# A change to a kernel

A Trainium2 kernel in raw Bass. Each change is traced through the code before it is run; then its result is given, and at the end why.

## The inputs

From the reference program:

~~~python
D_MODEL = 1024
BATCH = 1
SEQ = 512
DEPTH = 1
CHUNK = 64
GMLP_BLOCK = 128
GMLP_WIDTH = D_MODEL
GMLP_GROUPS = 8
GMLP_GROUP_DIM = GMLP_WIDTH // GMLP_GROUPS
MLSTM_HEADS = 4
MLSTM_HEAD_DIM = 256
MLSTM_WIDTH = MLSTM_HEADS * MLSTM_HEAD_DIM
CONV_K = 4
FFN_DIM = 4 * D_MODEL
EPS = 1e-6
OFF_U = 0
OFF_V = OFF_U + GMLP_WIDTH
OFF_Q = OFF_V + GMLP_WIDTH
OFF_K = OFF_Q + MLSTM_WIDTH
OFF_MV = OFF_K + MLSTM_WIDTH
OFF_O = OFF_MV + MLSTM_WIDTH
OFF_I = OFF_O + MLSTM_WIDTH
OFF_F = OFF_I + MLSTM_HEADS
OFF_GA = OFF_F + MLSTM_HEADS
OFF_GB = OFF_GA + D_MODEL
IN_COLS = OFF_GB + D_MODEL
_first_inputs = first_inputs
_narrow_inputs = first_inputs
DEPTH_2 = 2
HEAD_DIM = 64
A_HEADS = 4
DILATED_PATTERNS = ((128, 1), (512, 4), (2048, 16))
WIN_BLOCK = 64
B_HEADS = 8
MLA_Q_LORA = 384
MLA_KV_LORA = 256
MLA_NOPE = 64
MLA_ROPE = 32
MLA_V = 64
ROPE_THETA = 10000.0
C_HEADS = 4
DIFF_QK = 32
DIFF_V = 64
D_FF = 2816
QUERY_BLOCK = 128
NEG_INF = -1e30
def setup_inputs(seed=0):
    out = dict(first_inputs(seed))
    for name, value in second_inputs(seed + 1).items():
        if name != "x":
            out[name + "_2"] = value
    return out
def setup_inputs(seed=0):
    import zlib
    import numpy as np
    out = dict(_drawn_inputs(seed))
    spreads = {}
    factors = {'conv_b': 6.487,
     'ffn1_norm_2': 8.0,
     'mix_norm_2': 8.0,
     'mla_q_norm_2': 8.0,
     'mla_w_uq_2': 5.788,
     'mla_kv_norm_2': 8.0,
     'diff_lambda_q1_2': 8.0,
     'diff_lambda_k1_2': 8.0,
     'diff_lambda_q2_2': 8.0,
     'diff_lambda_k2_2': 8.0,
     'diff_head_norm_2': 41.789,
     'ffn2_norm_2': 8.0,
     'final_norm_2': 8.061}
    for name, (base, spread) in spreads.items():
        noise = np.random.default_rng([zlib.crc32(name.encode()), seed]).standard_normal(out[name].shape)
        drawn = base * np.exp(spread * noise) if base else spread * noise
        out[name] = __import__('jax').numpy.asarray(drawn.astype(out[name].dtype))
    for name, factor in factors.items():
        out[name] = (out[name] * factor).astype(out[name].dtype)
    return out
~~~

## The kernel

This version passes the check below. Parts that the changes do not touch are left out, as marked.

~~~python
import math
from contextlib import ExitStack
import numpy as np
import concourse.bass as bass
from concourse import mybir
F32 = mybir.dt.float32
I32 = mybir.dt.int32
ACT = mybir.ActivationFunctionType
ALU = mybir.AluOpType
AX_X = mybir.AxisListType.X
P = 128
S = 512
ST = S // P
D = 1024
DT = D // P
EPS = 1e-6
TWO_PI = 2.0 * math.pi
HEADS = 4
HEAD_DIM = 256
VT = HEAD_DIM // P
GROUPS = 8
CONV_K = 4
# ... lines 23 to 26 left out
NOPE, ROPE = 64, 32
Q_TILES, KV_TILES = 3, 2
SCALE_A = 64.0**-0.5
SCALE_B = (NOPE + ROPE) ** -0.5
# ... lines 31 to 41 left out
ORDER_1 = (each("ada0", 8) + each("v", 4) + each("u", 4) + each("ga", 4)
           + [x for c in range(8) for x in (("qk", c), ("ada1", c))]
           + each("mv", 2) + each("ada2", 1) + each("mv", 2, 2) + each("ada2", 1, 1)
           + [x for c in range(4) for x in (("o", c), ("ada2", 2 + c))]
# ... lines 46 to 52 stand in the diff
LAYER_CHUNKS = sum(n for _, n in CHUNKS_2)
LAYER_TILES = sum(n for _, n in TILES_2)
assert LAYER_CHUNKS % RING == 0 and LAYER_TILES % BANKS == 0
SHAPES = {"u": (8, 16, 8, 8), "ga": (8, 16, 8, 8), "qk": (8, 16, 16, 8), "o": (8, 16, 8, 8),
          "gb": (8, 16, 8, 8), "out1": (8, 16, 8, 8),
# ... lines 58 to 62 left out
FF_HALF = FF_TILES // 2
FF_QUADS = [list(range(4 * n, 4 * n + 4)) for n in range(FF_HALF // 4)]
DOWN_PAIRS = DT // 2
# ... lines 66 to 69 left out
    for layer in range(LAYERS):
# ... lines 71 to 73 left out
    for name, layer, n, groups in phases:
# ... lines 75 to 89 left out
    at, found = 0, {}
# ... lines 91 to 97 left out
    found, counts, at = {}, {}, 0
# ... lines 99 to 110 left out
COL1 = starts(COLS_1, [])
# ... lines 112 to 115 left out
N_COLS = N_COLS_1 + LAYERS * N_COLS_2
IDENT, SWAP, ONES, MEAN256, HEAD_ONES = range(5)
N_CONSTS = 5
# ... lines 119 to 153 left out
Q_IN, KV_IN, PE_IN, QC_IN, KC_IN, QA_IN, KA_IN = 0, 3, 5, 6, 8, 10, 12
def build(nc: bass.Bass, A: dict, out: bass.AP):
    with ExitStack() as ctx:
# ... lines 157 to 159 left out
        def sem(name):
            if name not in names:
                names[name] = ctx.enter_context(nc.semaphore(name))
            return names[name]
        h = sb("h", [P, DT, S])
        xn = sb("xn", [P, DT, S])
        ring = sb("ring", [P, RING, SLOT_UNITS * UNIT])
        cols = sb("cols", [P, N_COLS])
        rs = sb("rs", [P, S])
        consts = sb("consts_sb", [P, N_CONSTS, P])
        stat = sb("stat", [P, 64])
        mod = sb("mod", [P, 48])
        arena = sb("arena", [P, 33792])
        ps = ctx.enter_context(nc.psum_tensor("ps", [P, 8, S], F32))
        ident, swap, ones = consts[:, IDENT, :], consts[:, SWAP, :], consts[:, ONES, :]
        def part(at, tiles, width=S):
            return arena[:, at:at + tiles * width].rearrange("p (t s) -> p t s", t=tiles)
        merged = part(0, 8)
        qf = part(4096, 8)
        kf = part(8192, 8)
        mv = part(12288, 4, D)
        so = part(16384, 8)
# ... lines 182 to 189 stand in the diff
        bs_row = part(13312, GROUPS, P)
        mix_base = part(14336, GROUPS, P)
        hid1 = part(0, FF_TILES)
        rows = arena[0:4, 26624:26624 + 8 * S].rearrange("p (t s) -> p t s", t=8)
        wif = arena[:, 0:DT * 36].rearrange("p (k m) -> p k m", k=DT)
        gate_b = sb("gate_b", [4, 2])
        gain_a = stat[:, 48:56]
        r_col = stat[:, 56:60]
        cact = stat[:, 0:8]
        gain1 = stat[:, 8:16]
# ... lines 200 to 205 stand in the diff
        bn_mv = sb("bn_mv", [P, ST, 2])
        hid2 = part(0, F_TILES)
        hid_t = arena[:, 11264:19712].rearrange("p (j q s) -> p j q s", j=3, q=F_HALF)
        xn_t = arena[:, 19712:23808].rearrange("p (j q s) -> p j q s", j=4, q=4)
        rq = arena[:, 23808:24320]
        square_of = part(27392, 2)
        gate_w = arena[:, 26624:27392].rearrange("p (b s) -> p b s", b=3)
        up_w = sb("up_w", [P, 1, S])
        hid1_t = arena[:, 16384:25600].rearrange("p (j q s) -> p j q s", j=3, q=12)
        xn1_t = [arena[:, at:at + 4 * HALF].rearrange("p (q s) -> p q s", q=4) for at in (25600, 27392, 28416)]
        sums = arena[:, 29696:33792].rearrange("p (c w) -> p c w", c=2)
# ... lines 217 to 250 left out
        def wait(eng, name, value):
            if not (isinstance(value, int) and value <= 0):
                eng.wait_ge(sem(name), value)
        def wait_chunk(pe, name, c, it=0, per_it=0, layer=0):
            slot, before = chunk(name, c, it, per_it, layer)
            pe.wait_ge(sem(f"landed{slot}"), 16 * before + 16)
        def wait_bank(pe, name, t, it=0, per_it=0, layer=0):
            b, before = bank(name, t, it, per_it, layer)
            wait(pe, f"evacuated{b}", before)
        def wait_evacuated(eng, name, t, it=0, per_it=0, layer=0):
            b, before = bank(name, t, it, per_it, layer)
            eng.wait_ge(sem(f"evacuated{b}"), before + 1)
        def evacuated_count(name, t, layer=0):
            b, before = bank(name, t, 0, 0, layer)
            return sem(f"evacuated{b}"), before + 1
        def evacuated(name, t):
            return sem(f"evacuated{TILE_AT[name, t] % BANKS}")
        def bank_ap(name, t):
            return ps[:, TILE_AT[name, t] % BANKS, :]
# ... lines 270 to 273 left out
        def steps(eng, total, per_body, body, peel=0):
            full = total // per_body
            for it in range(full):
                body(it, range(per_body))
            if total % per_body:
                body(full, range(total % per_body))
        def wait_tile(eng, name, u, it=0, layer=0):
            K, upc, total, per = SHAPES[name]
            it, u = it + u // per, u % per
            unit = u * K + K - 1
            if (unit + 1) % upc == 0:
                slot, before = chunk(name, unit // upc, it, per * K // upc, layer)
                eng.wait_ge(sem(f"used{slot}"), before + 1)
            else:
# ... lines 288 to 299 stand in the diff
                        if k == 0:
                            wait_bank(pe, name, u, it, per, layer)
                        if ready is not None and u == 0:
                            pe.wait_ge(*ready(k))
                        slot = chunk(name, unit // upc, it, per_chunks, layer)[0]
                        w = ring[:, slot, (unit % upc) * UNIT:(unit % upc + 1) * UNIT]
                        mm = nc.tensor.matmul(bank_ap(name, u), w, moving(k), start=(k == 0), stop=(k == K - 1))
                        if (unit + 1) % upc == 0:
                            mm.then_inc(sem(f"used{slot}"), 1)
# ... lines 309 to 315 stand in the diff
                wait_chunk(pe, name, 2 * half + c, layer=layer)
            for st in range(ST):
                wait_bank(pe, name, tile_base + st, layer=layer)
                for k in range(DT):
                    slot = chunk(name, 2 * half + k // 4, 0, 0, layer)[0]
                    w = ring[:, slot, (k % 4) * S:(k % 4 + 1) * S]
                    mm = nc.tensor.matmul(bank_ap(name, tile_base + st), xn[:, k, st * P:(st + 1) * P], w,
                                          start=(k == 0), stop=(k == DT - 1))
                    if st == ST - 1 and k % 4 == 3:
                        mm.then_inc(sem(f"used{slot}"), 1)
                    elif k == DT - 1:
                        mm.then_inc(sem(f"{name}_tile"), 1)
        def wait_token_tile(eng, name, half, st, layer=0, halves=2):
# ... lines 329 to 331 left out
            else:
                eng.wait_ge(sem(f"{name}_tile"), 3 * half + st + 1 + layer * 3 * halves)
# ... lines 334 to 337 left out
        def act_square(act, q, slot_buf, src, scale=1.0):
            wait(act, "sq_added", q - 1)
            nc.scalar.activation(slot_buf, src, ACT.Square, scale=scale).then_inc(sem("sq_made"), 1)
# ... lines 341 to 348 left out
        def pe_norm_sums(pe, last_square):
            pe.wait_ge(sem("sq_added"), last_square)
            for st in range(ST):
                mm = nc.tensor.matmul(ps[:, 7, st:st + 1], ssq[:, st * P:(st + 1) * P], ones[:, 0:1],
                                      start=True, stop=True)
            mm.then_inc(sem("nrm_sum"), 1)
# ... lines 355 to 357 left out
        def dve_norm(dve, n, width):
# ... lines 359 to 363 left out
            for st in range(ST):
                last = nc.vector.tensor_scalar(ssq[:, st * P:(st + 1) * P], ident, nrm[:, 2, st:st + 1], None,
# ... lines 366 to 378 left out
        def _(sp):
            def load_one(name, src, units, total, layer):
                for c in range(total):
                    slot, before = chunk(name, c, 0, 0, layer)
                    wait(sp, f"used{slot}", before)
                    nc.sync.dma_start(ring[:, slot, 0:units * UNIT], src[layer * total + c, :, :])\
                        .then_inc(sem(f"landed{slot}"), 16)
            def load_down(name, src, layer):
                for c in range(3 * DOWN_PAIRS):
                    slot, before = chunk(name, c, 0, 0, layer)
                    cols_c = 4 * len(DOWN_QUADS[c % 3]) * UNIT
                    wait(sp, f"used{slot}", before)
                    nc.sync.dma_start(ring[:, slot, 0:cols_c], src[layer * 3 * DOWN_PAIRS + c, :, 0:cols_c])\
                        .then_inc(sem(f"landed{slot}"), 16)
            for name, c in ORDER_1:
                slot, before = chunk(name, c, 0, 0, 0)
                wait(sp, f"used{slot}", before)
# ... lines 396 to 411 left out
        def _(pool):
            nc.gpsimd.dma_start(cols[:, :], A["cols"]).then_inc(sem("in_cols"), 16)
            nc.gpsimd.dma_start(consts[:, :, :], A["consts"]).then_inc(sem("in_consts"), 16)
# ... lines 415 to 418 left out
            nc.gpsimd.dma_start(bs_row, A["bs_row"]).then_inc(sem("in_mix"), 16)
            nc.gpsimd.dma_start(lam_in[:, :, :, :], A["lam"]).then_inc(sem("in_lam"), 16)
            pool.wait_ge(sem("in_mix"), 32)
            nc.gpsimd.memset(ws_t[P // 2:P, :, 0:P // 2], 0.0).then_inc(sem("ws_masked"), 1)
# ... lines 423 to 429 stand in the diff
            def window(layer, n):
                if n > 2:
                    pool.wait_ge(sem("minima"), UNITS_2 * layer + 2 * (n - 3) + 2)
                nc.gpsimd.dma_start(bias_a(n), A["log_c"][n, :, :, :]).then_inc(sem(f"windows{n % 3}"), 16)
# ... lines 434 to 467 left out
        def _(pe):
            pe.wait_ge(sem("in_consts"), 16)
            pe_norm(pe, 0, 8)
            def ada_columns(g, tiles, bank):
                pe.wait_ge(sem("ada_summed"), g + 1)
                for n in tiles:
                    mm = nc.tensor.matmul(ps[:, bank, n:n + 1], ada_sum[g][:, n * P:(n + 1) * P], ones[:, 0:1],
                                          start=True, stop=True)
                mm.then_inc(sem("ada_columns"), 1)
# ... lines 477 to 479 left out
            for k in range(DT):
                pe.wait_ge(sem("xn1"), k + 1)
                if k == 0:
                    pe.wait_ge(sem("ada_made"), 2)
                mm = nc.tensor.matmul(ps[0:36, 5, :], wif[:, k, :], xn[:, k, :], start=(k == 0), stop=(k == DT - 1))
            mm.then_inc(sem("gates_made"), 1)
# ... lines 486 to 489 left out
            for half in range(2):
                wait(pe, "ws_base", 4 * half)
                nc.tensor.matmul(ps[:, 4, :], ones, ws_t[:, 4 * half:4 * half + 4, :], start=True, stop=True)\
                    .then_inc(sem("ws_sums"), 1)
            for g in range(GROUPS):
                wait_bank(pe, "mix", g)
                pe.wait_ge(sem("v_normed"), ST)
                for nb in range(ST):
                    mm = nc.tensor.matmul(bank_ap("mix", g)[:, nb * P:(nb + 1) * P], v_tok[:, nb, g * P:(g + 1) * P],
                                          ws_t[:, g, :], start=True, stop=True)
                mm.then_inc(sem("mix_tile"), 1)
            pe_product(pe, "ga", lambda k: xn[:, k, :])
            pe.wait_ge(sem("rows_ready"), 1)
            for st in range(ST):
                mm = nc.tensor.matmul(ps[:, 7, st * HEADS:(st + 1) * HEADS], rows[:, 2, st * P:(st + 1) * P],
                                      ident[0:HEADS, 0:HEADS], start=True, stop=True)
            mm.then_inc(sem("a_cols"), 1)
            for n in range(2 * HEADS):
                hd, which = n // 2, n % 2
                wait(pe, "spread_read", n - 1)
                pick = consts[0:HEADS, IDENT, hd:hd + 1].to_broadcast([HEADS, P])
                nc.tensor.matmul(ps[:, 4 + which, :], pick, rows[:, 4 + which, :], start=True, stop=True)\
                    .then_inc(sem("spread"), 1)
            pe_product(pe, "qk", lambda k: xn[:, k, :])
            for half in range(2):
# ... lines 515 to 523 stand in the diff
                    t = ST * hd + j
                    wait_bank(pe, "cell", t)
                    for v in range(VT):
                        mm = nc.tensor.matmul(bank_ap("cell", t)[:, 0:S - j * P],
# ... lines 528 to 564 stand in the diff
                number, chunk_number = SEVEN_AT[name, layer, pair], SEVEN_CHUNK_AT[name, layer, pair * len(groups)]
                bank0 = 4 * (number % 2)
                homes = {"a": (3, 0), "e": (0, 0), "b": (0, 1), "g": (1, 0), "d": (1, 1), "c": (2, 0), "f": (2, 1)}
                opened = set()
                wait(pe, "pair_taken", number - 1)
                read = ahead(bank0) if ahead is not None else {}
                for n, quads in enumerate(groups):
# ... lines 572 to 576 left out
                    places = [(product, i) for product in order for i in range(len(quads))]
                    if by_quads:
                        places = [(product, i) for i in range(len(quads)) for product in order]
                    for product, i in places:
                        at, half = homes[product]
# ... lines 582 to 591 left out
                        if ready is not None:
                            pe.wait_ge(*ready(product, quads[i]))
                        if at in read:
                            pe.wait_ge(*read.pop(at))
                        mm = nc.tensor.matmul(out_ap, w, operand(product, quads[i]), start=at not in opened,
                                              stop=last_chunk and i == len(quads) - 1, skip_group_check=True)
                        opened.add(at)
                        if last_chunk and product == "a" and i == len(quads) - 1:
                            mm.then_inc(sem("pair_a"), 1)
                        elif (product, i) == places[-1]:
                            mm.then_inc(sem(f"used{slot}"), 1)
# ... lines 603 to 622 left out
            def operand_ready(idx):
                def ready(product, quad):
# ... lines 625 to 632 left out
            def ff2_operand(product, q):
                late = q - 12
# ... lines 635 to 670 left out
            for layer in range(LAYERS):
# ... lines 672 to 701 left out
                for t in range(4):
                    wait_bank(pe, "uk", t, layer=layer)
                    for k in range(KV_TILES):
                        w = ring[:, slot, (t * KV_TILES + k) * UNIT:(t * KV_TILES + k + 1) * UNIT]
                        mm = nc.tensor.matmul(bank_ap("uk", t), w, proj[:, KV_IN + k, :], start=(k == 0),
                                              stop=(k == KV_TILES - 1))
                    mm.then_inc(sem("uk_tile"), 1)
                for t in range(ST):
                    wait_bank(pe, "uv", t, layer=layer)
                    for k in range(KV_TILES):
                        w = ring[:, slot, (8 + 4 * k) * UNIT:(12 + 4 * k) * UNIT]
                        mm = nc.tensor.matmul(bank_ap("uv", t), proj[:, KV_IN + k, t * P:(t + 1) * P], w,
                                              start=(k == 0), stop=(k == KV_TILES - 1))
                    mm.then_inc(sem("uv_tile" if t < ST - 1 else f"used{slot}"), 1)
                def scores(n):
# ... lines 717 to 730 left out
                    for u in range(2):
# ... lines 732 to 739 left out
                        mm = nc.tensor.matmul(ps[:, 2 * (n % 2) + u, :], q, k, start=True, stop=True)
                    mm.then_inc(sem("scores"), 1)
                def turn(n):
                    kind, _, i = step(n)
                    for u in ((i % 2,) if kind == "C" else (0, 1)):
# ... lines 745 to 750 left out
                        for kt in range(ST):
                            mm = nc.tensor.transpose(ps[:, 4 + u, kt * P:(kt + 1) * P],
                                                     prob(unit)[:, kt * P:(kt + 1) * P], ident)
                        mm.then_inc(sem(f"turned{4 + u}"), 1)
                def weigh(j):
# ... lines 756 to 759 left out
                    for kt in range(ST):
                        for u in range(2):
# ... lines 762 to 767 left out
                            mm = nc.tensor.matmul(ps[64 * u:64 * u + 64, 6 + j % 2, :], v, probs_t[2 * (j % 2) + u][:, kt, :],
# ... lines 769 to 772 left out
                    for i in range(ST):
                        for u in range(2):
                            mm = nc.tensor.matmul(ps[64 * u:64 * u + 64, 4, i * P:(i + 1) * P],
                                                  inv_p[:, j % 2, u, i:i + 1].to_broadcast([P, 64]), ident,
                                                  start=True, stop=True)
                    mm.then_inc(sem("turned4"), 1)
                def head_sums(c):
                    pe.wait_ge(sem("head_sq"), 2 * layer + c + 1)
                    wait(pe, "copied5", TURNS[1] * layer + TURN["head", c])
# ... lines 782 to 800 left out
        def _(act):
            act.wait_ge(sem("in_cols"), 16)
            nc.scalar.activation(cact, cols[:, COL1["c"]:COL1["c"] + DT], ACT.Silu).then_inc(sem("cact"), 1)
# ... lines 804 to 807 left out
            act.wait_ge(sem("ada_made"), 2)
            for k in range(DT):
                act.wait_ge(sem("scaled1"), k + 1)
                nc.scalar.activation(xn[:, k, :], xn[:, k, :], ACT.Identity, bias=mod[:, k:k + 1])\
                    .then_inc(sem("xn1"), 1)
            for half in range(2):
                for st in range(ST):
                    t = ST * half + st
                    wait_token_tile(act, "v", half, st)
                    nc.scalar.activation(v_tok[:, st, half * S:(half + 1) * S], bank_ap("v", t), ACT.Gelu_apprx_tanh)\
                        .then_inc(evacuated("v", t), 1)
            for t in range(8):
# ... lines 820 to 827 stand in the diff
            nc.scalar.activation(rows[:, 2, :], rows[:, 2, :], ACT.Exp, scale=-1.0)
            act.drain()
            nc.scalar.activation(rows[:, 2, :], rows[:, 2, :], ACT.Ln, bias=1.0).then_inc(sem("f_log"), 1)
            act.wait_ge(sem("m_rows"), 1)
            nc.scalar.activation(rows[:, 5, :], rows[:, 5, :], ACT.Exp, scale=-1.0).then_inc(sem("rows_ready"), 1)
            for t in range(8):
                wait_tile(act, "ga", t)
                wait(act, "ga_used", t - 3)
                nc.scalar.activation(tmp[:, t % 4, :], bank_ap("ga", t), ACT.Sigmoid)\
# ... lines 837 to 854 stand in the diff
            for t in range(8):
                wait_tile(act, "gb", t)
# ... lines 857 to 875 stand in the diff
                wait_evacuated(act, "out1", t)
                act_square(act, SQUARES["n2", 0] + t, tmp[:, t % 2, :], h[:, t, :])
            act_norm(act, 1)
            for k in range(DT):
                act.wait_ge(sem("scaled2"), k + 1)
                nc.scalar.activation(xn[:, k, :], xn[:, k, :], ACT.Identity, bias=mod[:, 24 + k:25 + k])\
                    .then_inc(sem("xn2"), 1)
            def take_first(number):
                act.wait_ge(sem("pair_a"), number + 1)
                wait(act, "pair_taken", number)
                nc.scalar.activation(gate_w[:, 2, :], ps[:, 4 * (number % 2) + 3, 0:HALF], ACT.Copy)\
# ... lines 887 to 889 left out
            def gained(tiles, gain):
                for u in tiles:
                    nc.scalar.activation(xn[:, u, :], h[:, u, :], ACT.Copy, scale=gain(u)).then_inc(sem("xg"), 1)
# ... lines 893 to 905 left out
            def root(name, layer, dst):
                act.wait_ge(sem("row_recip"), ROW_AT[name, layer] + 1)
                nc.scalar.activation(dst, dst, ACT.Sqrt).then_inc(sem("row_root"), 1)
            def ffn(tag, layer, gain):
                at = 2 * layer + (tag == "b")
                for p in range(F_TILES):
                    take_first(SEVEN_AT["up_" + tag, layer, p])
                    if p == 0:
                        root(tag, layer, rs[:, :])
                        if at == 0:
                            nc.scalar.activation(rq, rq, ACT.Sqrt).then_inc(sem("row_root"), 1)
# ... lines 917 to 934 left out
            for layer in range(LAYERS):
# ... lines 936 to 960 left out
                for t in range(6):
                    wait_tile(act, "uq", t, 0, layer)
                    if t > 1:
                        hd = 2 * t - 4
                        nc.scalar.activation(q_b[0:64, hd, :], bank_ap("uq", t)[0:64], ACT.Copy, scale=SCALE_B)
                        last = nc.scalar.activation(q_b[64:128, hd + 1, :], bank_ap("uq", t)[64:128], ACT.Copy,
                                                    scale=SCALE_B)
                    else:
                        last = nc.scalar.activation(qr[:, t, :], bank_ap("uq", t), ACT.Copy, scale=SCALE_B)
# ... lines 970 to 982 left out
                def exps(n):
                    kind, g, i = step(n)
                    j = pair_of(n)
                    for u in range(2):
                        unit = 2 * n + u
                        act.wait_ge(sem("minima"), UNITS_2 * layer + unit + 1)
                        dst = prob(unit)
# ... lines 990 to 993 left out
                        nc.scalar.activation(dst, ps[:, 2 * (n % 2) + u, :] if kind == "B" else dst, ACT.Exp,
                                             bias=minima[:, unit % 8:unit % 8 + 1], scale=1.0 if kind == "B" else -1.0,
                                             accum_out=total).then_inc(sem("exps"), 1)
# ... lines 997 to 1034 left out
        def _(dve):
            nc.vector.memset(ssq[:, :], 0.0)
            nc.vector.memset(rs[:, :], 0.0)
            def ada_chunk(g, k):
                name = f"ada{g}"
                slot, before = chunk(name, k, 0, 0, 0)
                dve.wait_ge(sem(f"landed{slot}"), 16 * before + 16)
                w = ring[:, slot, 0:2 * D]
                if k == 0:
                    last = nc.vector.tensor_scalar(ada_sum[g], w, cact[:, 0:1], None, ALU.mult)
                else:
                    last = nc.vector.scalar_tensor_tensor(ada_sum[g], w, cact[:, k:k + 1], ada_sum[g], ALU.mult, ALU.add)
                last.then_inc(sem(f"used{slot}"), 1)
                drained = dve.drain()
                if k == DT - 1:
                    drained.then_inc(sem("ada_summed"), 1)
            def ada_take(count, bank, at, n):
                dve.wait_ge(sem("ada_columns"), count)
# ... lines 1053 to 1055 left out
                    .then_inc(sem("ada_made"), 1)
# ... lines 1057 to 1099 left out
            nc.vector.reciprocal(nrm[:, 1, :], nrm[:, 0, :]).then_inc(sem("v_var"), 1)
            dve.wait_ge(sem("v_root"), 1)
# ... lines 1102 to 1133 left out
            for g in range(GROUPS):
                dve.wait_ge(sem("mix_tile"), g + 1)
                base = mix_base[:, g:g + 1, :].to_broadcast([P, ST, P])
                nc.vector.scalar_tensor_tensor(merged[:, g, :].rearrange("p (b t) -> p b t", b=ST),
                                               bank_ap("mix", g).rearrange("p (b t) -> p b t", b=ST),
                                               cols[:, COL1["ln_g"] + g:COL1["ln_g"] + g + 1], base,
                                               ALU.mult, ALU.add).then_inc(evacuated("mix", g), 1)
# ... lines 1141 to 1149 left out
            for t in range(16):
                wait_tile(dve, "qk", t % 8, t // 8)
                wait(dve, "qk_silu", t - 3)
                acc, src = tmp[:, t % 4, :], bank_ap("qk", t % 8)
                def tap(j, t=t):
                    return cols[:, COL1["conv_w"] + 16 * j + t:COL1["conv_w"] + 16 * j + t + 1]
                nc.vector.tensor_scalar(acc, src, tap(CONV_K - 1), cols[:, COL1["conv_b"] + t:COL1["conv_b"] + t + 1],
                                        ALU.mult, ALU.add)
                for back in range(1, CONV_K):
                    dve.drain()
                    last = nc.vector.scalar_tensor_tensor(acc[:, back:S], src[:, 0:S - back], tap(CONV_K - 1 - back),
                                                          acc[:, back:S], ALU.mult, ALU.add)
                last.then_inc(evacuated("qk", t % 8), 1)
                if t % 2:
# ... lines 1164 to 1245 stand in the diff
                                               ALU.mult, ALU.add).then_inc(evacuated("out1", t), 1)
                dve_add_square(dve, SQUARES["n2", 0] + t, tmp[:, t % 2, :])
            def next_sums(chunk_number):
                name, layer, c, quads = SEVEN_CHUNKS[chunk_number]
# ... lines 1250 to 1261 left out
                nc.vector.tensor_tensor(s4, a12, s2, ALU.subtract).then_inc(sem("summed"), 1)
# ... lines 1263 to 1283 left out
            def operand_sums(b11, b12, b21, b22, t3, t2, t4, ready):
                nc.vector.tensor_tensor(t3, b22, b12, ALU.subtract).then_inc(*ready[0])
# ... lines 1286 to 1300 left out
            def hid1_sums(q):
                r, late = q + FF_HALF, q - 12
# ... lines 1303 to 1326 left out
            for p in range(DOWN_PAIRS):
                c = SEVEN_CHUNK_AT["ff2", 0, p * len(FF_QUADS)]
                last = p == DOWN_PAIRS - 1
# ... lines 1330 to 1640 left out
    K = w.shape[0] // P
# ... lines 1642 to 1644 left out
    K = w.shape[0] // P
    t = w.reshape(K, P, -1, P).transpose(0, 2, 1, 3)
    chunks = np.zeros((len(pairs) * len(groups), P, 16 * P), np.float32)
    for c, ((m0, m1), group) in enumerate((p, g) for p in pairs for g in groups):
# ... lines 1649 to 1652 left out
    K = w.shape[0] // P
# ... lines 1654 to 1680 left out
        for layer in range(LAYERS):
# ... lines 1682 to 1690 left out
    order = np.concatenate([b0 + np.arange(384), b0 + 384 + np.arange(256), kpe, c0 + np.arange(512),
                            a0 + np.arange(512)])
# ... lines 1693 to 1696 left out
    for layer in range(LAYERS):
# ... lines 1698 to 1710 left out
    half = ROPE // 2
# ... lines 1712 to 1718 left out
    for scale, odd in ((SCALE_A, 0), (SCALE_C, 1)):
        parts += [np.repeat([[-scale / SLOPES[2 * (2 * t + u) + odd]] for u in range(2)], 64, axis=0) for t in range(2)]
    for layer in range(LAYERS):
# ... lines 1722 to 1729 left out
    consts = np.zeros((P, N_CONSTS, P), np.float32)
    i = np.arange(P)
    consts[i, IDENT, i] = 1.0
# ... lines 1733 to 1755 left out
~~~

## The check

Each version is built for the chip and then run in the instruction-level simulator with its race detector on. The run must end, and the outputs must be finite and agree with the reference within bounds. A version can fail by a data race, a semaphore race, a deadlock, NaN or inf, wrong values, a read of memory that it has not written, or a refusal by the build. The simulator fills memory that was never written with NaN and refuses most reads of bytes that still belong to an earlier tile.

## Change 1, to the kernel above

~~~diff
--- before.py
+++ after.py
@@ -46,7 +46,7 @@
            + [("gb", 0), ("ada2", 6), ("gb", 1), ("ada2", 7), ("gb", 2), ("gb", 3)]
            + each("out1", 4) + each("ff1", 16) + each("ff2", 16))
 TILES_1 = [("v", 8), ("u", 8), ("mix", 8), ("ga", 8), ("qk", 16), ("mv", 8), ("o", 8),
-           ("gb", 8), ("cell", 16), ("out1", 8)]
+           ("cell", 4), ("gb", 8), ("cell", 12), ("out1", 8)]
 CHUNKS_2 = [("up_a", 22), ("down_a", 12), ("in", 7), ("in_v", 2), ("uq", 2), ("ukv", 1), ("out2", 4),
             ("up_b", 22), ("down_b", 12)]
 TILES_2 = [("in_v", 4), ("uq", 4), ("turn", 1), ("uq", 2), ("turn", 1), ("uk", 4), ("uv", 4), ("out2", 8)]
@@ -182,8 +182,9 @@
         tmp = part(20480, 4)
         neg_m = part(22528, 4)
         e_mt = part(24576, 4)
-        cell_s = part(26624, 4)
-        cell_w = part(28672, 4)
+        def cell_w(hd, j):
+            at = (30720, 32000, 26624, 28672)[hd] + (0, 512, 896, 1152)[j]
+            return arena[:, at:at + S - j * P]
         v_tok = part(4096, 4, D)
         gu = kf
         ws_t = part(12288, GROUPS, P)
@@ -200,6 +201,7 @@
         gain2 = stat[:, 16:24]
         ada_sum = [arena[:, at:at + 2 * D] for at in (26624, 26624, 28672)]
         a_col = stat[:, 24:40].rearrange("p (t h) -> p t h", t=ST)
+        mv_mean = stat[:, 40:56].rearrange("p (t h) -> p t h", t=ST)
         ssq = sb("ssq", [P, S])
         nrm = sb("nrm", [P, 3, ST])
         bn = sb("bn", [P, ST, 2, 6])
@@ -288,12 +290,16 @@
                 mids = [x for x in range(per) if (x * K + K) % upc]
                 all_mids = sum(1 for x in range(total) if (x * K + K) % upc)
                 eng.wait_ge(sem(f"{name}_tile"), mids.index(u) + 1 + it * len(mids) + layer * all_mids)
-        def pe_product(pe, name, moving, layer=0, ready=None, between=None):
+        def pe_product(pe, name, moving, layer=0, ready=None, between=None, late=None):
             K, upc, total, per = SHAPES[name]
             per_chunks = per * K // upc
             def body(it, places):
-                for u in places:
-                    for k in range(K):
+                order = [[(u, k) for k in range(K)] for u in places]
+                if late is not None:
+                    order[:2] = [[(u, k) for u in (0, 1) for k in range(late)],
+                                 [(u, k) for u in (0, 1) for k in range(late, K)]]
+                for group in order:
+                    for u, k in group:
                         unit = u * K + k
                         if unit % upc == 0:
                             wait_chunk(pe, name, unit // upc, it, per_chunks, layer)
@@ -309,7 +315,7 @@
                         elif k == K - 1:
                             mm.then_inc(sem(f"{name}_tile"), 1)
                     if between is not None:
-                        between(it * per + u)
+                        between(it * per + group[-1][0])
             steps(nc.tensor, total, per, body)
         def pe_token_product(pe, name, half, tile_base, layer=0):
             for c in range(2):
@@ -423,7 +429,7 @@
             for hd in range(HEADS):
                 for j in range(ST):
                     pool.wait_ge(sem("cell_exp"), ST * hd + j + 1)
-                    nc.gpsimd.affine_select(out=cell_w[:, j, 0:P], in_=cell_w[:, j, 0:P],
+                    nc.gpsimd.affine_select(out=cell_w(hd, j)[:, 0:P], in_=cell_w(hd, j)[:, 0:P],
                                             compare_op=ALU.is_ge, fill=0.0, base=0,
                                             pattern=[[1, P]], channel_multiplier=-1)\
                         .then_inc(sem("cell_masked"), 1)
@@ -515,9 +521,6 @@
                 pe_token_product(pe, "mv", half, ST * half)
             ada_columns(1, range(16), 6)
             pe_product(pe, "o", lambda k: xn[:, k, :])
-            pe_product(pe, "gb", lambda k: xn[:, k, :])
-            pe.wait_ge(sem("ada_made"), 3)
-            ada_columns(2, range(16), 6)
             pe.wait_ge(sem("qk_silu"), 16)
             def cell_scores(hd):
                 for j in range(ST):
@@ -528,37 +531,42 @@
                                               kf[:, VT * hd + v, j * P:(j + 1) * P],
                                               qf[:, VT * hd + v, j * P:S], start=(v == 0), stop=(v == VT - 1))
                     mm.then_inc(sem("cell_tile"), 1)
-            def cell_sums(hd):
-                wait(pe, "cell_h", VT * hd)
+            def cell_values(hd):
                 for v in range(VT + 1):
+                    if v < VT:
+                        wait(pe, "cell_sq", VT * (hd - 1) + v + 1)
+                        wait(pe, "cell_gated", VT * (hd - 1) + v + 1)
+                    else:
+                        wait(pe, "cell_floor", hd)
                     for j in range(ST):
                         if v == 0:
                             wait_evacuated(pe, "cell", ST * hd + j)
                         w = mv[:, j, hd * HEAD_DIM + v * P:hd * HEAD_DIM + (v + 1) * P] if v < VT else ones
-                        mm = nc.tensor.matmul(ps[:, 4 + v, j * P:S], w, cell_s[:, j, 0:S - j * P],
+                        mm = nc.tensor.matmul(ps[:, 4 + v, j * P:S], w, cell_w(hd, j),
                                               start=(j == 0), stop=(j == ST - 1))
-                mm.then_inc(sem("cell_sums"), 1)
-            def cell_norm(hd):
-                mean = consts[:, MEAN256, :]
-                pe.wait_ge(sem("cell_h"), VT * hd + VT)
+                    mm.then_inc(sem("cell_values" if v < VT else "cell_sums"), 1)
+            def cell_squares(hd):
                 wait(pe, "cell_var_read", hd)
                 for v in range(VT):
-                    mm = nc.tensor.matmul(ps[:, 7, :], mean, qf[:, VT * hd + v, :], start=(v == 0), stop=(v == VT - 1))
-                mm.then_inc(sem("cell_mean"), 1)
-                pe.wait_ge(sem("cell_sq"), VT * hd + VT)
-                for v in range(VT):
-                    mm = nc.tensor.matmul(ps[:, 7, :], mean, tmp[:, v, :], start=(v == 0), stop=(v == VT - 1))
+                    pe.wait_ge(sem("cell_sq"), VT * hd + v + 1)
+                    mm = nc.tensor.matmul(ps[:, 7, :], consts[:, MEAN256, :], tmp[:, (VT * hd + v) % 4, :],
+                                          start=(v == 0), stop=(v == VT - 1))
                 mm.then_inc(sem("cell_var"), 1)
-            for t in range(ST, 2 * ST):
-                wait_evacuated(pe, "mv", t)
             cell_scores(0)
+            pe_product(pe, "gb", lambda k: xn[:, k, :])
+            pe.wait_ge(sem("ada_made"), 3)
+            ada_columns(2, range(16), 6)
+            pe.wait_ge(sem("mv_centred"), ST * HEADS)
+            pe.wait_ge(sem("spread_read"), 2 * HEADS)
+            pe.wait_ge(sem("a_cols_read"), 1)
             for hd in range(HEADS):
                 if hd + 1 < HEADS:
                     cell_scores(hd + 1)
-                cell_sums(hd)
-                cell_norm(hd)
-            pe.wait_ge(sem("merged_ready"), DT)
-            pe_product(pe, "out1", lambda k: merged[:, k, :])
+                if hd == 0:
+                    pe.wait_ge(sem("ada_made"), 4)
+                cell_values(hd)
+                cell_squares(hd)
+            pe_product(pe, "out1", lambda k: merged[:, k, :], 0, lambda k: (sem("merged_ready"), k + 1), None, 6)
             pe_norm(pe, 1, 16)
             pe.wait_ge(sem("xn2"), DT)
             def seven(name, layer, pair, groups, operand, ready=None, order="aebdgcf", by_quads=False, ahead=None):
@@ -820,8 +828,9 @@
                 wait_tile(act, "u", t)
                 nc.scalar.activation(gu[:, t, :], bank_ap("u", t), ACT.Gelu_apprx_tanh)\
                     .then_inc(evacuated("u", t), 1)
-            act.wait_ge(sem("v_var"), 1)
-            nc.scalar.activation(nrm[:, 2, :], nrm[:, 1, :], ACT.Sqrt).then_inc(sem("v_root"), 1)
+                if t == 2:
+                    act.wait_ge(sem("v_var"), 1)
+                    nc.scalar.activation(nrm[:, 2, :], nrm[:, 1, :], ACT.Sqrt).then_inc(sem("v_root"), 1)
             act.wait_ge(sem("lam_dots"), 2 * LAYERS)
             nc.scalar.activation(lam_s[:, :], lam_s[:, :], ACT.Exp).then_inc(sem("lam_exp"), 1)
             act.wait_ge(sem("f_abs"), 1)
@@ -837,18 +846,32 @@
                     .then_inc(evacuated("ga", t), 1)
             for n in range(2 * HEADS):
                 act.wait_ge(sem("spread"), n + 1)
-                dst = (neg_m, e_mt)[n % 2]
-                nc.scalar.activation(dst[:, n // 2, :], ps[:, 4 + n % 2, :], ACT.Copy).then_inc(sem("spread_read"), 1)
+                if n % 2 == 0:
+                    last = nc.scalar.activation(neg_m[:, n // 2, :], ps[:, 4, :], ACT.Copy)
+                else:
+                    last = nc.scalar.activation(e_mt[:, n // 2, :], ps[:, 5, :], ACT.Square, scale=EPS**0.5)
+                last.then_inc(sem("spread_read"), 1)
             for t in range(16):
                 wait_evacuated(act, "qk", t)
                 dst = qf[:, t, :] if t < 8 else kf[:, t - 8, :]
                 nc.scalar.activation(dst, tmp[:, t % 4, :], ACT.Silu).then_inc(sem("qk_silu"), 1)
+            def cell_exp(hd):
+                for j in range(ST):
+                    act.wait_ge(sem("cell_arg"), ST * hd + j + 1)
+                    nc.scalar.activation(cell_w(hd, j), cell_w(hd, j), ACT.Exp).then_inc(sem("cell_exp"), 1)
+            cell_exp(0)
+            cell_exp(1)
             for half in range(2):
                 for st in range(ST):
                     t = ST * half + st
                     wait_token_tile(act, "mv", half, st)
-                    nc.scalar.activation(mv[:, st, half * S:(half + 1) * S], bank_ap("mv", t), ACT.Copy)\
-                        .then_inc(evacuated("mv", t), 1)
+                    for n in range(2):
+                        hd = 2 * half + n
+                        last = nc.scalar.activation(mv[:, st, hd * HEAD_DIM:(hd + 1) * HEAD_DIM],
+                                                    bank_ap("mv", t)[:, n * HEAD_DIM:(n + 1) * HEAD_DIM], ACT.Copy,
+                                                    accum_out=mv_mean[:, st, hd:hd + 1])
+                    last.then_inc(evacuated("mv", t), 1)
+            cell_exp(2)
             for t in range(8):
                 wait_tile(act, "o", t)
                 nc.scalar.activation(so[:, t, :], bank_ap("o", t), ACT.Sigmoid).then_inc(evacuated("o", t), 1)
@@ -857,19 +880,14 @@
                 wait(act, "gb_used", t - 3)
                 nc.scalar.activation(tmp[:, t % 4, :], bank_ap("gb", t), ACT.Sigmoid)\
                     .then_inc(evacuated("gb", t), 1)
-            def cell_exp(hd):
-                for j in range(ST):
-                    act.wait_ge(sem("cell_arg"), ST * hd + j + 1)
-                    w = cell_w[:, j, 0:S - j * P]
-                    nc.scalar.activation(w, w, ACT.Exp).then_inc(sem("cell_exp"), 1)
-            cell_exp(0)
+            cell_exp(3)
+            act.wait_ge(sem("gb_used"), 8)
             for hd in range(HEADS):
-                if hd + 1 < HEADS:
-                    cell_exp(hd + 1)
                 for v in range(VT):
-                    act.wait_ge(sem("cell_centred"), VT * hd + v + 1)
-                    nc.scalar.activation(tmp[:, v, :], qf[:, VT * hd + v, :], ACT.Square).then_inc(sem("cell_sq"), 1)
-            for hd in range(HEADS):
+                    act.wait_ge(sem("cell_values"), VT * hd + v + 1)
+                    nc.scalar.activation(tmp[:, (VT * hd + v) % 4, :], ps[:, 4 + v, :], ACT.Square).then_inc(sem("cell_sq"), 1)
+                act.wait_ge(sem("cell_sums"), hd + 1)
+                nc.scalar.activation(neg_m[:, hd, :], ps[:, 6, :], ACT.Square, scale=EPS**0.5).then_inc(sem("cell_floor"), 1)
                 act.wait_ge(sem("cell_recip"), hd + 1)
                 nc.scalar.activation(e_mt[:, hd, :], e_mt[:, hd, :], ACT.Sqrt).then_inc(sem("cell_root"), 1)
             for t in range(DT):
@@ -1164,82 +1182,79 @@
                     dve.wait_ge(sem("spread"), 2 * HEADS)
                     ada_chunk(1, t // 2)
             dve.wait_ge(sem("a_cols"), 1)
-            nc.vector.tensor_copy(stat[:, 24:40], ps[:, 7, 0:ST * HEADS])
+            nc.vector.tensor_copy(stat[:, 24:40], ps[:, 7, 0:ST * HEADS]).then_inc(sem("a_cols_read"), 1)
             dve.drain()
-            for k in range(3):
+            def cell_args(hd):
+                for j in range(ST):
+                    nc.vector.tensor_scalar(cell_w(hd, j), neg_m[:, hd, j * P:S], a_col[:, j, hd:hd + 1],
+                                            0.0, ALU.add, ALU.min).then_inc(sem("cell_arg"), 1)
+            def centre(half):
+                for st in range(ST):
+                    wait_evacuated(dve, "mv", ST * half + st)
+                means = mv_mean[:, :, 2 * half:2 * half + 2]
+                nc.vector.tensor_scalar(means, means, 1.0 / HEAD_DIM, None, ALU.mult)
+                dve.drain()
+                for hd in (2 * half, 2 * half + 1):
+                    for st in range(ST):
+                        values = mv[:, st, hd * HEAD_DIM:(hd + 1) * HEAD_DIM]
+                        nc.vector.tensor_scalar(values, values, mv_mean[:, st, hd:hd + 1], None, ALU.subtract)\
+                            .then_inc(sem("mv_centred"), 1)
+            def cell_weights(hd):
+                for j in range(ST):
+                    t = ST * hd + j
+                    dve.wait_ge(sem("cell_tile"), t + 1)
+                    dve.wait_ge(sem("cell_masked"), t + 1)
+                    nc.vector.scalar_tensor_tensor(cell_w(hd, j), bank_ap("cell", t)[:, 0:S - j * P], HEAD_DIM**-0.5,
+                                                   cell_w(hd, j), ALU.mult, ALU.mult).then_inc(evacuated("cell", t), 1)
+            dve.wait_ge(sem("spread_read"), 2 * HEADS)
+            cell_args(0)
+            cell_args(1)
+            for k in range(2):
                 ada_chunk(2, k)
+            centre(0)
+            ada_chunk(2, 2)
             ada_take(3, 6, 16, 16)
+            cell_args(2)
+            centre(1)
             for k in range(3, 6):
                 ada_chunk(2, k)
+            cell_weights(0)
             for t in range(8):
                 wait_evacuated(dve, "gb", t)
                 wait_evacuated(dve, "o", t)
-                nc.vector.tensor_tensor(so[:, t, :], so[:, t, :], tmp[:, t % 4, :], ALU.mult)\
-                    .then_inc(sem("gb_used"), 1)
+                nc.vector.scalar_tensor_tensor(so[:, t, :], so[:, t, :], cols[:, COL1["hn_g"] + t:COL1["hn_g"] + t + 1],
+                                               tmp[:, t % 4, :], ALU.mult, ALU.mult).then_inc(sem("gb_used"), 1)
                 if t in (1, 3):
                     ada_chunk(2, 6 + t // 2)
             ada_take(4, 6, 32, 16)
             nc.vector.scalar_tensor_tensor(gain2, mod[:, 32:40], 1.0, cols[:, COL1["norm2"]:COL1["norm2"] + 8],
                                            ALU.add, ALU.mult)
-            dve.wait_ge(sem("spread_read"), 2 * HEADS)
-            def cell_args(hd):
-                for j in range(ST):
-                    nc.vector.tensor_scalar(cell_w[:, j, 0:S - j * P], neg_m[:, hd, j * P:S], a_col[:, j, hd:hd + 1],
-                                            0.0, ALU.add, ALU.min).then_inc(sem("cell_arg"), 1)
-            def cell_weights(hd):
-                wait(dve, "cell_sums", hd)
-                for j in range(ST):
-                    t = ST * hd + j
-                    dve.wait_ge(sem("cell_tile"), t + 1)
-                    dve.wait_ge(sem("cell_masked"), t + 1)
-                    nc.vector.scalar_tensor_tensor(cell_s[:, j, 0:S - j * P], bank_ap("cell", t)[:, 0:S - j * P],
-                                                   HEAD_DIM**-0.5, cell_w[:, j, 0:S - j * P], ALU.mult, ALU.mult)\
-                        .then_inc(evacuated("cell", t), 1)
+            cell_args(3)
             def cell_out(hd):
-                dve.wait_ge(sem("cell_sums"), hd + 1)
-                nc.vector.tensor_copy(tmp[:, 2, :], ps[:, 6, :])
-                dve.drain()
-                nc.vector.scalar_tensor_tensor(tmp[:, 3, :], tmp[:, 2, :], -1.0, tmp[:, 2, :], ALU.mult, ALU.max)
-                dve.drain()
-                nc.vector.tensor_tensor(tmp[:, 2, :], tmp[:, 3, :], e_mt[:, hd, :], ALU.max)
-                dve.drain()
-                nc.vector.reciprocal(tmp[:, 3, :], tmp[:, 2, :])
-                dve.drain()
-                for v in range(VT):
-                    nc.vector.tensor_tensor(qf[:, VT * hd + v, :], ps[:, 4 + v, :], tmp[:, 3, :], ALU.mult)\
-                        .then_inc(sem("cell_h"), 1)
-                dve.wait_ge(sem("cell_mean"), hd + 1)
-                for v in range(VT):
-                    nc.vector.tensor_tensor(qf[:, VT * hd + v, :], qf[:, VT * hd + v, :], ps[:, 7, :], ALU.subtract)\
-                        .then_inc(sem("cell_centred"), 1)
-                dve.wait_ge(sem("cell_var"), hd + 1)
-                nc.vector.tensor_scalar(tmp[:, 2, :], ps[:, 7, :], EPS, None, ALU.add)\
-                    .then_inc(sem("cell_var_read"), 1)
-                dve.drain()
-                nc.vector.reciprocal(e_mt[:, hd, :], tmp[:, 2, :]).then_inc(sem("cell_recip"), 1)
-                dve.drain()
-            cell_args(0)
-            cell_weights(0)
-            for hd in range(HEADS):
-                if hd + 1 < HEADS:
-                    dve.drain()
-                    cell_args(hd + 1)
-                    cell_weights(hd + 1)
-                cell_out(hd)
-            for hd in range(HEADS):
-                dve.wait_ge(sem("cell_root"), hd + 1)
                 for v in range(VT):
                     t = VT * hd + v
-                    nc.vector.scalar_tensor_tensor(qf[:, t, :], qf[:, t, :],
-                                                   cols[:, COL1["hn_g"] + t:COL1["hn_g"] + t + 1], e_mt[:, hd, :],
-                                                   ALU.mult, ALU.mult)
-                dve.drain()
+                    dve.wait_ge(sem("cell_values"), t + 1)
+                    nc.vector.tensor_tensor(qf[:, t, :], ps[:, 4 + v, :], so[:, t, :], ALU.mult)\
+                        .then_inc(sem("cell_gated"), 1)
+                dve.wait_ge(sem("cell_floor"), hd + 1)
+                nc.vector.tensor_tensor(e_mt[:, hd, :], e_mt[:, hd, :], neg_m[:, hd, :], ALU.max)
+                dve.drain()
+                dve.wait_ge(sem("cell_var"), hd + 1)
+                nc.vector.scalar_tensor_tensor(e_mt[:, hd, :], ps[:, 7, :], 1e-36, e_mt[:, hd, :], ALU.max, ALU.add)\
+                    .then_inc(sem("cell_var_read"), 1)
+                dve.drain()
+                nc.vector.reciprocal(e_mt[:, hd, :], e_mt[:, hd, :]).then_inc(sem("cell_recip"), 1)
+                dve.wait_ge(sem("cell_root"), hd + 1)
                 for t in (VT * hd, VT * hd + 1):
-                    nc.vector.tensor_tensor(qf[:, t, :], qf[:, t, :], so[:, t, :], ALU.mult)
+                    nc.vector.tensor_tensor(qf[:, t, :], qf[:, t, :], e_mt[:, hd, :], ALU.mult)
                 dve.drain()
                 for t in (VT * hd, VT * hd + 1):
                     nc.vector.tensor_tensor(merged[:, t, :], merged[:, t, :], qf[:, t, :], ALU.add)\
                         .then_inc(sem("merged_ready"), 1)
+            for hd in range(HEADS):
+                if hd + 1 < HEADS:
+                    cell_weights(hd + 1)
+                cell_out(hd)
             for t in range(8):
                 wait_tile(dve, "out1", t)
                 nc.vector.scalar_tensor_tensor(h[:, t, :], bank_ap("out1", t), mod[:, 16 + t:17 + t], h[:, t, :],
~~~

### Trace

1. Hunks in order.
- TILES_1: `("cell", 4)` before `("gb", 8)`, `("cell", 12)` after.
- `cell_s` is gone. `cell_w(hd, j)` takes arena bases 30720, 32000, 26624, 28672.
- `mv_mean` = stat 40:56.
- `pe_product` gains `late`.
- Pool masks `cell_w(hd, j)`.
- PE: `cell_scores(0)` moves before gb. `cell_values`/`cell_squares` replace sums/norm (banks 4 to 7). out1 uses `ready` and late=6.
- ACT: `v_root` is issued inside the u loop; spread squares `e_mt`; exps move earlier; mv copies get `accum_out`; squares and the floor come from PSUM.
- DVE: new `centre`, in-place weights, gain folded into `so`, new `cell_out`.

2. Bank numbering. Both orders give 16 cell and 8 gb tiles. A name listed twice already occurs (`uq` 4, then 2). PE issues o, cell 0..3, gb 0..7, cell 4..15, out1, which matches the list. The `evacuated` counters are incremented by DVE for cell and ACT for gb. gb on a bank starts only after `wait_bank` sees the cell evacuation, so the two incrementers are ordered.

3. Arena. Widths are 512, 384, 256, 128, so a head takes 1280 columns: head 0 is 30720..32000, head 1 32000..33280, head 2 26624..27904, head 3 28672..29952. The arena ends at 33792. Heads 2 and 3 overlap `rows` (26624..30720) and `ada_sum`. Head 2's first write, `cell_args(2)`, follows `ada_take(3, ...)`, whose `ada_columns` wait means PE has read `ada_sum[1]`. Head 3's follows `ada_take(4, ...)`, after `ada_sum[2]` was read. `rows` was last read by the spread matmuls, and DVE waited `spread` 8 in the qk loop. No overlap is left unordered among the printed users. Hidden aliases above 30720 cannot be judged.

4. `mv_mean` overlaps `gain_a` in 48:56. Lifetimes would collide if `gain_a` were written before `centre(1)`. Its writer is not printed, so nothing is charged. ACT writes column st*4+hd; `centre(0)` touches only h=0,1 while ACT may write h=2,3, so the elements are disjoint. ACT is strict FIFO and the second copy carries the increment. `centre` drains between scaling the means and using them as pointer scalars, which the Trainium skill's VectorE page says matters for same-engine reads.

5. Can the new order stall? DVE waits `spread_read` 8, which ACT gives after ga. `cell_args(0)` and `(1)` release ACT's two exps, then ACT drains mv. DVE takes ada2 chunks 0 and 1; `centre(0)` needs mv 0..3. `ada_take(3)` needs PE's `ada_columns(1)`, issued after all mv tiles and before o. `cell_args(2)` then releases ACT's `cell_exp(2)` and the o evacuations. Chunks 3..5 interleave with o in ORDER_1. `cell_weights(0)` needs scores 0, after o, and Pool masks 1..4. Next gb runs with its tmp ring, then `ada_take(4)`, `cell_args(3)` and `cell_exp(3)`. Every edge points backwards.

6. The moved `v_root`: could DVE need u tiles 3..7 before `v_var`? The printed producer concerns v statistics; intervening lines are left out. No printed wait makes a cycle.

7. Head loop. PE values(0) waits are -1 and 0, skipped; it first waits `mv_centred` 16, `spread_read` 8, `a_cols_read` 1 and `ada_made` 4, which release banks 4 to 7. Head 1, v=0 waits `cell_sq` 1 and `cell_gated` 1; v=1 waits 2 and 2; the denominator waits `cell_floor` 1. Head 3 waits 5, 6 and 3. So both readers of each bank are finished before the overwrite. Bank 7 is protected by `cell_var_read`.

8. tmp slots: head 2 reuses 0 and 1. ACT passed `cell_recip` 1, which follows DVE's `cell_var` wait, so PE has read head 0's squares. The gb users ended at `gb_used` 8.

9. `neg_m[:, hd, :]` becomes the floor. Its old reader `cell_args` is done, since ACT waited `cell_arg` 16. `e_mt` passes DVE, then ACT by `cell_recip`, then back by `cell_root`; drains separate the DVE steps. `qf` is overwritten after `cell_values`, later on PE than that head's scores.

10. Two readers of one bank: ACT `Square` of `ps[:, 4 + v, :]` and DVE `tensor_tensor` on the same bank both wait only for `cell_values`. Head 0 may keep DVE busy in `cell_weights(1)`, but at v=1 nothing separates them. The Trainium skill's PSUM page says ScalarE-read with VectorE-read in one bank and quadrant raises `PSUM_COLLISION` on the chip. Neither access writes, so there is no stale or changed data in the ordinary sense of a race. Whether this check reports read against read is not printed. This stays the open risk.

11. Arithmetic. Old: h = n/d, d = max(|s|, e), result (h-mean)/sqrt(var h + EPS). Multiplying through by d gives (n-mean n)/sqrt(var n + EPS·d²). Centred mv columns give n - mean n; MEAN256 over squares gives var n. `Square` with scale EPS**0.5 gives EPS·s² and EPS·e², and their max is EPS·d². The 1e-36 floor keeps the reciprocal finite. hn_g, once applied to `qf`, is now in `so`; the product is the same.

12. out1 with late=6: groups are tiles 0,1 at k 0..5, then 0,1 at k 6,7. Waits at u=0 reach `merged_ready` 7 and 8 before u=1 uses those k. The tiles lie in separate banks, so their starts do not disturb each other. Unit 15 still comes last and releases the slot; unit 7 gives `out1_tile`. Other calls keep the old order, including `between`.

13. Operand legality: ACT and DVE read at most one PSUM tensor each, and Pool touches only SBUF. `cell_weights` writes in place with equal patterns.

14. Weighing: waits, slots, lifetimes and algebra close. The riskiest new access is the pair of reads on banks 4 and 5. Overwrite is closed by PE's `cell_sq` and `cell_gated` waits, but mutual overlap is not closed. If the detector counts two reads of one bank, the result would be B; otherwise a pass is expected. The forecast is a pass with that reservation.

Verdict before the run: it passes the check (chance of passing: 66 in 100).

### Result

The version failed with a data race.

~~~text
PsumBankConflict: PSUM bank conflict (core 0): Activation READ(ps) and the earlier DVE READ(ps) both use PSUM bank 4, partitions 0-31, and nothing orders them: the earlier instruction is DVE instruction #245 and engine Activation is only synchronized with DVE instructions through #240.
Prior Instruction I-11920 : DVE TensorTensor wait:S[cell_values]>=1 out=[dt.float32@arena_set+4096:[[33792, 128], [1, 512]]] in=[dt.float32@ps_set+2048:[[4096, 128], [1, 512]], dt.float32@arena_set+16384:[[33792, 128], [1, 512]]] op=AluOpType.mult  update:S[cell_gated]++1
Current Instruction I-9852 : ACT Activation wait:S[cell_values]>=1 out=[dt.float32@arena_set+20480:[[33792, 128], [1, 512]]] in=[dt.float32@ps_set+2048:[[4096, 128], [1, 512]], 0, 1, 0] func=ActivationFunctionType.Square  update:S[cell_sq]++1
~~~

## Trying a fix

Step 10 found it: the message pairs DVE #245, bank 4, with ACT's `Square`, both waiting only for `cell_values` 1, while Activation knows DVE through #240. One read must wait for the other; DVE waiting for `cell_sq` covers banks 4 and 5 in every head.

~~~diff
--- before.py
+++ after.py
@@ -1234,5 +1234,5 @@
                 for v in range(VT):
                     t = VT * hd + v
-                    dve.wait_ge(sem("cell_values"), t + 1)
+                    dve.wait_ge(sem("cell_sq"), t + 1)
                     nc.vector.tensor_tensor(qf[:, t, :], ps[:, 4 + v, :], so[:, t, :], ALU.mult)\
                         .then_inc(sem("cell_gated"), 1)
~~~

`cell_sq` t + 1 comes from the ACT read of the same bank, which itself waited for `cell_values` t + 1, so PE's write stays ordered too. The next head's ACT read follows DVE through PE's `cell_gated` wait. No cycle arises: ACT's squares need only `gb_used` 8, PE's values and earlier heads' `cell_recip`. What remains is a later fault hidden by this stop, such as wrong values or an alias in left-out lines. Chance of passing: 85 in 100.

The patched version passed the check.

The pass confirms that ordering DVE's read behind ACT's is enough here; the patched version was not run on a chip. The patch cures the fault: it forbids the overlap of the two reads of one bank and fixes ACT as the first reader. The `cell_sq` wait in `cell_values` is now implied by the `cell_gated` wait beside it, and was already implied by the `cell_sq` waits in the previous head's `cell_squares`; it could go, while those in `cell_squares` must stay. The forecast's "need only" omits `cell_arg` 16, which `cell_exp(3)` awaits earlier on ACT; `cell_args(3)` precedes `cell_out`, so no cycle follows.

## Why change 1 failed

The deciding rule is on the Trainium skill's PSUM page: two engines may not use one bank and quadrant at once, reads against reads included. Before the change, ACT squared `qf` in SBUF and only DVE read banks 4 and 5 in the head loop, so no such pair existed. On a chip the harm comes when the reads overlap: colliding readers mostly get wrong data.

The trace in hindsight. Step 10 found the exact pair and the rule, then discounted both: "Neither access writes, so there is no stale or changed data in the ordinary sense of a race", and "Whether this check reports read against read is not printed". The PSUM page cited in that step includes reads against reads, so two reads that both wait only for `cell_values` were reason enough to forecast a failure. Step 14 instead kept a known hardware error as a reservation on a pass.

Step 10 stresses "at v=1"; the reported pair is at v=0, where a busy `cell_weights(1)` may delay DVE's read but orders nothing against ACT's. Step 7 is right that PE waits for both readers, but that protects the overwrite, not the readers from each other.

To carry over. When a change lets two of TensorE, ScalarE and VectorE access one PSUM bank and quadrant, look for an order between the two accesses, even when both are reads or touch different columns; a wait that only guards the next overwrite does not order two readers against each other.
